# Shorter start, layer-boundary norm sums and final scaling: load order, pre-added squares, moved row sums, gain applied early, batched output

A Trainium2 kernel in raw Bass, reviewed for correctness before it was run.

## The reference

~~~python
import jax, jax.numpy as jnp
from jax import lax
import numpy as np
D_MODEL = 2048
BATCH = 1
SEQ = 256
DEPTH = 2
D_MIX = D_MODEL
GLA_HEADS = 6
GLA_DK = 64
GLA_DV = 128
GLA_GATE_RANK = 16
GLA_GATE_TEMP = 16.0
GLA_CHUNK = 64
GLA_WIDTH = GLA_HEADS * GLA_DV
MLA_HEADS = 6
MLA_Q_LORA = 384
MLA_KV_LORA = 256
MLA_NOPE = 128
MLA_ROPE = 64
MLA_DV = 128
MLA_WIDTH = MLA_HEADS * MLA_DV
ROPE_THETA = 10000.0
Q_BLOCK = 128
CONV_CH = D_MIX - GLA_WIDTH - MLA_WIDTH
CONV_K = 3
EPS = 1e-6
IN_SPLIT_SIZES = (
    GLA_HEADS * GLA_DK,
    GLA_HEADS * GLA_DK,
    GLA_WIDTH,
    2 * GLA_GATE_RANK,
    MLA_Q_LORA,
    MLA_KV_LORA,
    MLA_ROPE,
    CONV_CH,
    CONV_CH,
    CONV_CH,
    D_MIX,
)
IN_DIM = sum(IN_SPLIT_SIZES)
kernel_name = "bidir_hybrid_gla_mla_shortconv_adaln"
def rms_norm(x, g):
    xf = x.astype(jnp.float32)
    y = xf * lax.rsqrt(jnp.mean(xf * xf, axis=-1, keepdims=True) + EPS)
    return (y * g.astype(jnp.float32)).astype(x.dtype)
def rope(x, cos, sin):
    x1, x2 = jnp.split(x.astype(jnp.float32), 2, axis=-1)
    out = jnp.concatenate([x1 * cos - x2 * sin, x2 * cos + x1 * sin], axis=-1)
    return out.astype(x.dtype)
def gla_chunked(q, k, v, log_a, strict):
    bsz, s, h, dk = q.shape
    dv = v.shape[-1]
    n = s // GLA_CHUNK
    def to_chunks(t):
        return t.reshape(bsz, n, GLA_CHUNK, h, t.shape[-1]).transpose(0, 3, 1, 2, 4).astype(jnp.float32)
    q, k, v, g = to_chunks(q), to_chunks(k), to_chunks(v), to_chunks(log_a)
    b = jnp.cumsum(g, axis=3)
    b_last = b[:, :, :, -1:, :]
    q_dec = q * jnp.exp(b)
    k_inv = k * jnp.exp(-b)
    k_to_end = k * jnp.exp(b_last - b)
    scores = jnp.einsum('bhncd,bhnjd->bhncj', q_dec, k_inv)
    mask = jnp.tril(jnp.ones((GLA_CHUNK, GLA_CHUNK), dtype=bool), k=-1 if strict else 0)
    o_intra = jnp.einsum('bhncj,bhnje->bhnce', jnp.where(mask, scores, 0.0), v)
    chunk_kv = jnp.einsum('bhncd,bhnce->bhnde', k_to_end, v)
    chunk_decay = jnp.exp(b_last[:, :, :, 0, :])
    def step(state, inp):
        decay, kv = inp
        return decay[..., None] * state + kv, state
    init = jnp.zeros((bsz, h, dk, dv), jnp.float32)
    _, s_before = lax.scan(step, init, (jnp.moveaxis(chunk_decay, 2, 0), jnp.moveaxis(chunk_kv, 2, 0)))
    s_before = jnp.moveaxis(s_before, 0, 2)
    o = o_intra + jnp.einsum('bhncd,bhnde->bhnce', q_dec, s_before)
    return o.transpose(0, 2, 3, 1, 4).reshape(bsz, s, h, dv)
def mla_attention(q_nope, q_rope, k_nope, k_rope, v):
    bsz, s, h, _ = q_nope.shape
    nb = s // Q_BLOCK
    scale = (MLA_NOPE + MLA_ROPE) ** -0.5
    def blocks(t):
        return t.reshape(bsz, nb, Q_BLOCK, *t.shape[2:]).swapaxes(0, 1)
    def attend(qb):
        qn, qr = qb
        sc = jnp.einsum('bqhd,bkhd->bhqk', qn, k_nope) + jnp.einsum('bqhr,bkr->bhqk', qr, k_rope)
        p = jax.nn.softmax(sc.astype(jnp.float32) * scale, axis=-1).astype(v.dtype)
        return jnp.einsum('bhqk,bkhd->bqhd', p, v)
    o = lax.map(attend, (blocks(q_nope), blocks(q_rope)))
    return o.swapaxes(0, 1).reshape(bsz, s, h * v.shape[-1])
def hybrid_layer(x, c_act, cos, sin, ada_w, ada_b, norm_g, w_in,
                 gla_wg_f, gla_bg_f, gla_wg_b, gla_bg_b, gla_norm_g,
                 mla_q_norm_g, mla_kv_norm_g, mla_w_uq, mla_w_ukv, mla_out_g,
                 conv_w, conv_out_g, w_out):
    bsz, s, _ = x.shape
    shift, scale, gate = jnp.split(c_act @ ada_w + ada_b, 3, axis=-1)
    h = rms_norm(x, norm_g) * (1.0 + scale[:, None, :]) + shift[:, None, :]
    proj = h @ w_in
    split_idx = [int(i) for i in np.cumsum(IN_SPLIT_SIZES)[:-1]]
    (gq, gk, gv, g_lr, mq, mkv, mkr, cb, cc, cx, z) = jnp.split(proj, split_idx, axis=-1)
    q = gq.reshape(bsz, s, GLA_HEADS, GLA_DK) * (GLA_DK ** -0.5)
    k = gk.reshape(bsz, s, GLA_HEADS, GLA_DK)
    v = gv.reshape(bsz, s, GLA_HEADS, GLA_DV)
    lr_f, lr_b = jnp.split(g_lr, 2, axis=-1)
    la_f = jax.nn.log_sigmoid((lr_f @ gla_wg_f + gla_bg_f).astype(jnp.float32)) / GLA_GATE_TEMP
    la_b = jax.nn.log_sigmoid((lr_b @ gla_wg_b + gla_bg_b).astype(jnp.float32)) / GLA_GATE_TEMP
    la_f = la_f.reshape(bsz, s, GLA_HEADS, GLA_DK)
    la_b = la_b.reshape(bsz, s, GLA_HEADS, GLA_DK)
    o_fwd = gla_chunked(q, k, v, la_f, strict=False)
    o_bwd = jnp.flip(gla_chunked(jnp.flip(q, 1), jnp.flip(k, 1), jnp.flip(v, 1), jnp.flip(la_b, 1), strict=True), 1)
    o_gla = rms_norm((o_fwd + o_bwd).astype(x.dtype), gla_norm_g).reshape(bsz, s, GLA_WIDTH)
    cq = rms_norm(mq, mla_q_norm_g)
    qm = (cq @ mla_w_uq).reshape(bsz, s, MLA_HEADS, MLA_NOPE + MLA_ROPE)
    q_nope, q_rope = qm[..., :MLA_NOPE], rope(qm[..., MLA_NOPE:], cos[:, :, None, :], sin[:, :, None, :])
    ckv = rms_norm(mkv, mla_kv_norm_g)
    kv = (ckv @ mla_w_ukv).reshape(bsz, s, MLA_HEADS, MLA_NOPE + MLA_DV)
    k_nope, v_m = kv[..., :MLA_NOPE], kv[..., MLA_NOPE:]
    k_rope = rope(mkr, cos, sin)
    o_mla = rms_norm(mla_attention(q_nope, q_rope, k_nope, k_rope, v_m), mla_out_g)
    u = cc * cx
    up = jnp.pad(u, ((0, 0), (1, 1), (0, 0)))
    conv = up[:, :-2] * conv_w[0] + up[:, 1:-1] * conv_w[1] + up[:, 2:] * conv_w[2]
    o_conv = rms_norm(cb * conv, conv_out_g)
    y = jnp.concatenate([o_gla, o_mla, o_conv], axis=-1) * jax.nn.silu(z)
    return x + gate[:, None, :] * (y @ w_out)
def setup_inputs(seed: int = 0) -> dict:
    key = jax.random.key(seed)
    ks = jax.random.split(key, 24)
    f32 = jnp.float32
    def nrm(k, shape, std):
        return std * jax.random.normal(k, shape, f32)
    def gain(k, shape):
        return 1.0 + 0.1 * jax.random.normal(k, shape, f32)
    L = DEPTH
    offsets = jax.random.randint(ks[2], (BATCH, 1), 0, 1024, dtype=jnp.int32)
    positions = offsets + jnp.arange(SEQ, dtype=jnp.int32)[None, :]
    return {
        "x": nrm(ks[0], (BATCH, SEQ, D_MODEL), 1.0),
        "c": nrm(ks[1], (BATCH, D_MODEL), 1.0),
        "positions": positions,
        "ada_w": nrm(ks[3], (L, D_MODEL, 3 * D_MODEL), 0.5 * D_MODEL ** -0.5),
        "ada_b": nrm(ks[4], (L, 3 * D_MODEL), 0.02),
        "norm_g": gain(ks[5], (L, D_MODEL)),
        "w_in": nrm(ks[6], (L, D_MODEL, IN_DIM), D_MODEL ** -0.5),
        "gla_wg_f": nrm(ks[7], (L, GLA_GATE_RANK, GLA_HEADS * GLA_DK), GLA_GATE_RANK ** -0.5),
        "gla_bg_f": nrm(ks[8], (L, GLA_HEADS * GLA_DK), 0.1),
        "gla_wg_b": nrm(ks[9], (L, GLA_GATE_RANK, GLA_HEADS * GLA_DK), GLA_GATE_RANK ** -0.5),
        "gla_bg_b": nrm(ks[10], (L, GLA_HEADS * GLA_DK), 0.1),
        "gla_norm_g": gain(ks[11], (L, GLA_DV)),
        "mla_q_norm_g": gain(ks[12], (L, MLA_Q_LORA)),
        "mla_kv_norm_g": gain(ks[13], (L, MLA_KV_LORA)),
        "mla_w_uq": nrm(ks[14], (L, MLA_Q_LORA, MLA_HEADS * (MLA_NOPE + MLA_ROPE)), MLA_Q_LORA ** -0.5),
        "mla_w_ukv": nrm(ks[15], (L, MLA_KV_LORA, MLA_HEADS * (MLA_NOPE + MLA_DV)), MLA_KV_LORA ** -0.5),
        "mla_out_g": gain(ks[16], (L, MLA_WIDTH)),
        "conv_w": nrm(ks[17], (L, CONV_K, CONV_CH), CONV_K ** -0.5),
        "conv_out_g": gain(ks[18], (L, CONV_CH)),
        "w_out": nrm(ks[19], (L, D_MIX, D_MODEL), D_MIX ** -0.5),
        "final_g": gain(ks[20], (D_MODEL,)),
    }
def reference(x, c, positions, ada_w, ada_b, norm_g, w_in,
              gla_wg_f, gla_bg_f, gla_wg_b, gla_bg_b, gla_norm_g,
              mla_q_norm_g, mla_kv_norm_g, mla_w_uq, mla_w_ukv, mla_out_g,
              conv_w, conv_out_g, w_out, final_g):
    inv_freq = ROPE_THETA ** (-jnp.arange(0, MLA_ROPE, 2, dtype=jnp.float32) / MLA_ROPE)
    ang = positions.astype(jnp.float32)[..., None] * inv_freq
    cos, sin = jnp.cos(ang), jnp.sin(ang)
    c_act = jax.nn.silu(c)
    h = x
    for l in range(DEPTH):
        h = hybrid_layer(h, c_act, cos, sin, ada_w[l], ada_b[l], norm_g[l], w_in[l],
                         gla_wg_f[l], gla_bg_f[l], gla_wg_b[l], gla_bg_b[l], gla_norm_g[l],
                         mla_q_norm_g[l], mla_kv_norm_g[l], mla_w_uq[l], mla_w_ukv[l], mla_out_g[l],
                         conv_w[l], conv_out_g[l], w_out[l])
    return rms_norm(h, final_g)
_drawn_inputs = setup_inputs
def setup_inputs(seed=0):
    import zlib
    import numpy as np
    out = dict(_drawn_inputs(seed))
    spreads = {}
    factors = {'gla_bg_f': 8.0,
     'gla_bg_b': 8.0,
     'gla_norm_g': 3.239,
     'mla_q_norm_g': 8.0,
     'mla_kv_norm_g': 3.119,
     'mla_out_g': 3.348,
     'conv_out_g': 3.967}
    for name, (base, spread) in spreads.items():
        noise = np.random.default_rng([zlib.crc32(name.encode()), seed]).standard_normal(out[name].shape)
        drawn = base * np.exp(spread * noise) if base else spread * noise
        out[name] = __import__('jax').numpy.asarray(drawn.astype(out[name].dtype))
    for name, factor in factors.items():
        out[name] = (out[name] * factor).astype(out[name].dtype)
    return out
~~~

## The kernel before

This version passed the check below.

Parts that the change does not touch are left out, as marked.

~~~python
from contextlib import ExitStack
import concourse.bass as bass
from concourse import mybir
P = 128
D = 2048
T = 256
DEPTH = 2
KT = D // P
HEADS = 6
PAIRS = HEADS // 2
DK = 64
CH = 64
NCH = T // CH
RANK = 16
QL, KVL = 384, 256
CONVT = 4
EPS = 1e-6
ROWS = 4
RING, SPLIT = 4, 3
AHEAD = 2
WIDE = 512
ADA_GROUPS = 3 * D // WIDE
SM_SCALE = (128 + 64) ** -0.5
GROUPS = (
# ... lines 25 to 31 left out
GROUP_AT = {g[0]: n for n, g in enumerate(GROUPS)}
NG = len(GROUPS)
SIDE = 4
CHUNKS = [(n, k) for k in range(4) for n in range(SIDE)] + [
    (n, k) for n, g in enumerate(GROUPS) if n >= SIDE for k in range(g[3])]
NC = len(CHUNKS)
FIRST_CHUNK = {g: min(i for i, (n, _) in enumerate(CHUNKS) if GROUPS[n][0] == g) for g in GROUP_AT}
LAST_CHUNK = {g: max(i for i, (n, _) in enumerate(CHUNKS) if GROUPS[n][0] == g) for g in GROUP_AT}
SIZES = [P * GROUPS[n][1] * GROUPS[n][2] for n, _ in CHUNKS]
STREAM_AT = [sum(SIZES[:i]) for i in range(NC + 1)]
Y_ORDER = [0, 1, 2, 3, 12, 13, 14, 15, 4, 5, 6, 7, 8, 9, 10, 11]
C_NORM, C_ADAB, C_BGF, C_BGB, C_GLAG, C_QG, C_KVG, C_MLAG, C_CW, C_CG = (
    0, 16, 64, 67, 70, 71, 74, 76, 82, 94)
SMALL = 98
K_ONES, K_ID, K_MF, K_MB, K_SCAN, K_SEL, K_SIGN, K_FREQ, K_EPS = 0, 128, 256, 512, 768, 1024, 1025, 1026, 1027
CONST = 1028
GATES_AT = LAST_CHUNK["gv0"]
GLA_AT = GATES_AT + 2
GLA_STEPS = 5
GLA_OUT = 5
GLAN_AT = GLA_AT + GLA_STEPS * (PAIRS - 1) + GLA_OUT + 1
CONVN_AT = LAST_CHUNK["conv3"] + 2
MLA_AT = LAST_CHUNK["vm1"] + 2
MLAN_AT = MLA_AT + HEADS + 3
PP_GROUPS = [g[0] for g in GROUPS if g[0] not in ("gq", "gk")]
LAT_AT = SIDE * 4
N_X, N_LAT, N_GLA, N_CONV, N_MLA, A_LAYER = 0, 1, 2, 5, 6, 7
NORMS = DEPTH * A_LAYER + 1
MAGIC = 1.5 * 2.0 ** 23
TWO_PI = (6.28125, 2029 / 2.0 ** 20, 6.283185307179586 - 6.28125 - 2029 / 2.0 ** 20)
# ... lines 62 to 71 left out
def h_due(l, c):
    return l == 0 and c in (3, 7, 11)
def startup(l, c):
    return l == 0 and c < 16
def groups_ended(l, c):
    if c < 0 or h_due(l, c):
        return range(0)
    return range(ada_before(l, c) // 4, ada_before(l, c + 1) // 4)
ADA_FIRST = [0]
for _l in range(DEPTH):
    ADA_FIRST.append(ADA_FIRST[-1] + 4 * len(ada_plan(_l)))
LOADS = []
for _l in range(DEPTH):
    LOADS += [("a", ADA_FIRST[_l] + n) for n in range(ada_before(_l, 0))]
    if _l == 0:
        LOADS += [("w", n) for n in range(AHEAD)]
    for _c in range(NC):
        LOADS += [("w", _l * NC + _c + AHEAD)] if _l * NC + _c + AHEAD < DEPTH * NC else []
        if _c + 1 < NC:
            LOADS += [("a", ADA_FIRST[_l] + n) for n in range(ada_before(_l, _c), ada_before(_l, _c + 1))]
PLACE = {key: i for i, key in enumerate(LOADS)}
def build(nc, xT, cT, posr, wstream, adastream, wg, small, finalg, const, out):
    F32, F32R, I32 = mybir.dt.float32, mybir.dt.float32r, mybir.dt.int32
    ALU, ACT, AX = mybir.AluOpType, mybir.ActivationFunctionType, mybir.AxisListType
    with ExitStack() as ctx:
        def sb(name, shape, dt=F32):
            return ctx.enter_context(nc.sbuf_tensor(name, shape, dt))
        def bank(name):
            return ctx.enter_context(nc.psum_tensor(name, [P, 512], F32))
        sems = {}
        def sem(name):
            if name not in sems:
                sems[name] = ctx.enter_context(nc.semaphore(name))
            return sems[name]
        x = sb("x", [P, KT, T])
        a_hi = sb("a_hi", [P, KT, T], F32R)
        a_lo = sb("a_lo", [P, KT, T], F32R)
        o = sb("o", [P, KT, T])
# ... lines 110 to 175 left out
        def gbanks(l, name):
            n = pp_no(l, name)
            return pp[2 * (n % 2)], pp[2 * (n % 2) + 1]
        def p(l, col, n=1):
            return par[:, l, col:col + n]
        ADA = [(l, g, k) for q in range(DEPTH) for l, g in ada_plan(q) for k in range(4)]
# ... lines 182 to 188 left out
        def _(sp):
            sp.dma_start(ct[:, :], cT).then_inc(sem("c_in"), 16)
            sp.dma_start(kst[:, :], const).then_inc(sem("const_in"), 16)
            sp.dma_start(pos_i[:, :], posr.partition_broadcast(P)).then_inc(sem("pos_in"), 16)
            sp.dma_start(par[:, :, :], small).then_inc(sem("par_in"), 16)
            for i, (kind, n) in enumerate(LOADS):
                if i >= RING:
                    before, m = LOADS[i - RING]
                    if before == "a":
                        sp.wait_ge(sem("ada_used"), m + 1)
                    else:
                        sp.wait_ge(sem("lo_ready"), m + 1)
                if kind == "a":
                    l, g, k = ADA[n]
                    src, cols = adastream[l, g, k], ROWS * WIDE
                else:
                    l, c = divmod(n, NC)
                    cols = GROUPS[CHUNKS[c][0]][1] * GROUPS[CHUNKS[c][0]][2]
                    src = wstream[l, STREAM_AT[c]:STREAM_AT[c + 1]].rearrange("(p n) -> p n", p=P)
                sp.dma_start(ring[:, i % RING, 0:cols], src).then_inc(sem(f"ring_in{i % RING}"), 16)
                if i == RING - 1:
                    sp.dma_start(x[:, :, :], xT).then_inc(sem("x_in"), 16)
                    sp.dma_start(wgs[DK:P, :, :], wg).then_inc(sem("wg_in"), 16)
                    sp.dma_start(fing[:, :], finalg).then_inc(sem("fin_in"), 16)
            for t in range(KT):
                sp.wait_ge(sem("final_ready"), t + 1)
                sp.dma_start(out[:, t, :], o[:, t, :]).then_inc(sem("out_done"), 16)
            sp.wait_ge(sem("out_done"), 16 * KT)
        @block.gpsimd
        def _(pool):
            pool.memset(cz[:, :, :], 0.0).then_inc(sem("cz_zero"), 1)
            pool.memset(st[:, :, :, :], 0.0).then_inc(sem("st_zero"), 1)
            pool.memset(u[:, :], 0.0).then_inc(sem("u_zero"), 1)
            def squares(tiles, ready, first):
                for i, t in enumerate(tiles):
                    n = first + i
                    if n >= 4:
                        pool.wait_ge(sem("osq_used"), n - 3)
                    pool.wait_ge(*ready(i))
                    pool.tensor_tensor(sqo[:, n % 4, :], o[:, t, :], o[:, t, :], ALU.mult
                                       ).then_inc(sem("osq_ready"), 1)
            def gate_z(l, i):
                for j in range(2):
                    pool.wait_ge(sem("silu_ready"), 8 * l + 2 * i + j + 1)
                    t = Y_ORDER[4 * i + 2 * j]
                    if i == 0:
                        pool.wait_ge(sem("onorm_gla"), 3 * (l + 1))
                    elif i == 1:
                        pool.wait_ge(sem("onorm_conv"), 4 * (l + 1))
                    else:
                        pool.wait_ge(sem("onorm_mla"), 6 * (l + 1))
                    pool.tensor_tensor(o[:, t:t + 2, :], o[:, t:t + 2, :],
                                       sz[:, j, :].rearrange("p (a b) -> p a b", a=2), ALU.mult
                                       ).then_inc(sem("y_ready"), 1)
            for l in range(DEPTH):
                for pr in range(PAIRS):
                    m = PAIRS * l + pr
                    key = o[:, 2 * pr + 1:2 * pr + 2, :].to_broadcast([P, 2, T])
                    pool.wait_ge(sem("expb_ready"), 2 * m + 2)
                    pool.tensor_tensor(e_k[:, :, :], key, e_k[:, :, :], ALU.mult).then_inc(sem("kinv_ready"), 1)
                    pool.wait_ge(sem("expe_ready"), m + 1)
                    pool.tensor_tensor(e_e[:, :, :], key, e_e[:, :, :], ALU.mult).then_inc(sem("kend_ready"), 1)
                squares(range(0, 6), lambda i: (sem("o_gla"), 6 * l + i + 1), 16 * l)
                squares(range(12, 16), lambda i: (sem("o_conv"), 4 * l + i + 1), 16 * l + 6)
                gate_z(l, 0)
                squares(range(6, 12), lambda i: (sem("o_mla"), 6 * l + i + 1), 16 * l + 10)
                for i in range(1, 4):
                    gate_z(l, i)
        @block.scalar
        def _(act):
            A = act.activation
            def split_hi(n):
                g, _ = CHUNKS[n % NC]
                cols = GROUPS[g][1] * GROUPS[g][2]
                landed(act, "w", n)
                if n >= SPLIT:
                    act.wait_ge(sem("chunk_done"), n - SPLIT + 1)
                A(w_hi[:, n % SPLIT, 0:cols], ring[:, slot("w", n), 0:cols], ACT.Identity
                  ).then_inc(sem("hi_ready"), 1)
            def ada_rows(m):
                act.wait_ge(sem("ada_used"), 4 * m + 4)
                if m >= 1:
                    act.wait_ge(sem("ada_turned"), m)
                A(arow[:, :], pa[:, :], ACT.Identity).then_inc(sem("arow_ready"), 1)
            def root(bk, norm, lo, hi, width):
                A(rs[:, norm, lo:hi], bk[:, lo:hi], ACT.Sqrt, bias=eps, scale=1.0 / width
                  ).then_inc(sem("root_ready"), 1)
            def h_hi(l, t):
                act.wait_ge(sem("hmul_ready"), 16 * l + t + 1)
                if t == 0 and l > 0:
                    act.wait_ge(sem("chunk_done"), chunk_no(l, 0))
                if t % 4 == 0:
                    act.wait_ge(sem("shift_ready"), 4 * l + t // 4 + 1)
                A(a_hi[:, t, :], tmp[:, t % 4, :], ACT.Identity, bias=acol[:, l, t:t + 1]
                  ).then_inc(sem("ahi_ready"), 1)
            def square_x(m):
                if m >= 16:
                    act.wait_ge(sem("x_ready"), m - 15)
                if m >= 4:
                    act.wait_ge(sem("xsq_used"), m - 3)
                A(sqx[:, m % 4, :], x[:, m % 16, :], ACT.Square).then_inc(sem("xsq_ready"), 1)
            def y_hi(l, part):
                act.wait_ge(sem("chunk_done"), chunk_no(l, FIRST_CHUNK["z3"] + part) + 1)
                for t in (4 * part, 4 * part + 2):
                    act.wait_ge(sem("y_ready"), 8 * l + t // 2 + 1)
                    copy(a_hi[:, t:t + 2, :], o[:, Y_ORDER[t]:Y_ORDER[t] + 2, :], "yhi_ready")
            def copy(dst, src, done):
                A(dst, src, ACT.Identity).then_inc(sem(done), 1)
            act.wait_ge(sem("c_in"), 16)
            act.wait_ge(sem("cz_zero"), 1)
            A(cz[:, :, 0], ct[:, :], ACT.Silu).then_inc(sem("cz_ready"), 1)
            ada_rows(0)
            act.wait_ge(sem("angle_ready"), 2)
            A(rope_cos[:, :], ang[:, 0:T], ACT.Sin).then_inc(sem("trig"), 1)
            A(rope_sin[:, :], ang[:, T:2 * T], ACT.Sin).then_inc(sem("trig"), 1)
            act.wait_ge(sem("x_in"), 16)
            act.wait_ge(sem("const_in"), 16)
            for m in range(16):
                square_x(m)
            act.wait_ge(sem("xsq_used"), 16)
            root(ps, N_X, 0, 2, D)
            for l in range(DEPTH):
                for m in range(1 if l == 0 else 0, ada_before(l, 0) // 4):
                    ada_rows(ADA_FIRST[l] // 4 + m)
                for t in range(4):
                    h_hi(l, t)
                if l == 0:
                    for n in range(AHEAD):
                        split_hi(n)
                for c, (g, k) in enumerate(CHUNKS):
                    n = chunk_no(l, c)
                    if n + AHEAD < DEPTH * NC:
                        split_hi(n + AHEAD)
                    if l > 0 and c % 4 == 2 and c < 12:
                        for t in range(c + 2, c + 6):
                            h_hi(l, t)
                    name = GROUPS[g][0]
                    gn = l * NG + g
                    i = int(name[-1]) if name[-1].isdigit() else 0
                    if k == GROUPS[g][3] - 1:
                        act.wait_ge(sem("chunk_done"), n + 1)
# ... lines 330 to 365 left out
                    if c == LAT_AT:
                        act.wait_ge(sem("lat_ready"), 3 * (l + 1))
                        for i in range(5):
                            if i == 4:
                                act.wait_ge(sem("latsq_used"), 5 * l + 1)
                            A(sqx[:, i % 4, :], lat[:, i, :], ACT.Square).then_inc(sem("latsq_ready"), 1)
                        act.wait_ge(sem("latsq_used"), 5 * l + 5)
                        root(pn, A_LAYER * l + N_LAT, 0, 2, QL)
# ... lines 374 to 389 left out
                    if 0 <= h < HEADS:
# ... lines 391 to 393 left out
                        for q in range(2):
                            A(prob[:, q, :], ps[:, q * T:q * T + T], ACT.Exp, bias=nmx[:, q:q + 1],
                              scale=SM_SCALE, accum_out=rsum[:, q:q + 1]).then_inc(sem("exp_ready"), 1)
                    if c == GATES_AT:
                        act.wait_ge(sem("gx_ready"), 6 * (l + 1))
                        A(gt, cs[:, :, :].rearrange("p a b -> p (a b)"), ACT.Abs).then_inc(sem("abs_ready"), 1)
                        act.wait_ge(sem("abs_ready"), l + 1)
                        A(gt, gt, ACT.Exp, scale=-1.0).then_inc(sem("eabs_ready"), 1)
                        act.wait_ge(sem("eabs_ready"), l + 1)
                        A(gt, gt, ACT.Ln, bias=1.0).then_inc(sem("ln_ready"), 1)
                    for pr in range(PAIRS):
                        s0 = GLA_AT + GLA_STEPS * pr
                        m = PAIRS * l + pr
                        if c == s0:
# ... lines 408 to 410 left out
                            both = cs[:, 2 * pr:2 * pr + 2, :]
                            A(e_q[:, :, :], both, ACT.Exp, scale=1 / 16).then_inc(sem("expb_ready"), 1)
                            A(e_k[:, :, :], both, ACT.Exp, scale=-1 / 16).then_inc(sem("expb_ready"), 1)
                            act.wait_ge(sem("bdiff_ready"), 2 * m + 2)
                            A(e_e[:, :, :], e_e[:, :, :], ACT.Exp, scale=1 / 16).then_inc(sem("expe_ready"), 1)
                        if c == s0 + 3:
                            act.wait_ge(sem("keT_psum"), m + 1)
# ... lines 418 to 424 left out
                    for pr in range(PAIRS):
                        if c == GLAN_AT + pr:
                            act.wait_ge(sem("osq_used"), 16 * l + 2 + 2 * pr)
                            root((pt, ps, pt)[pr], A_LAYER * l + N_GLA + pr, 0, 4, P)
                    if c == CONVN_AT:
                        act.wait_ge(sem("osq_used"), 16 * l + 10)
                        root(pn, A_LAYER * l + N_CONV, 0, 2, CONVT * P)
                    if c == MLAN_AT:
                        act.wait_ge(sem("osq_used"), 16 * l + 16)
                        root(pn, A_LAYER * l + N_MLA, 0, 2, HEADS * P)
                    part = c - FIRST_CHUNK["z3"] - 1
                    if 0 <= part < 3:
                        y_hi(l, part)
                    if part == 2:
                        y_hi(l, 3)
                    if name[:3] == "out" and k == 3:
                        for j in range(4):
                            square_x(16 * (l + 1) + 4 * i + j)
                    if c + 1 < NC:
                        for m in range(ada_before(l, c) // 4, ada_before(l, c + 1) // 4):
                            ada_rows(ADA_FIRST[l] // 4 + m)
                    if h_due(l, c):
                        for t in range(c + 1, c + 5):
                            h_hi(l, t)
                act.wait_ge(sem("xsq_used"), 16 * (l + 2))
                root(ps, A_LAYER * (l + 1), 0, 2, D)
        @block.tensor
        def _(pe):
            def ada_chunk(n):
                l, g, k = ADA[n]
                landed(pe, "a", n)
                if k == 0 and n >= 4:
                    pe.wait_ge(sem("ada_biased"), n // 4)
                for r in range(ROWS):
                    mm = pe.matmul(pa[32 * r:32 * r + 32, :], cz[:, ROWS * k + r, :],
                                   ring[:, slot("a", n), r * WIDE:(r + 1) * WIDE],
                                   start=(k == 0), stop=(k == 3))
                mm.then_inc(sem("ada_used"), 1)
            def ada_turn(m):
                pe.wait_ge(sem("arow_ready"), m + 1)
                for j in range(4):
                    mm = pe.matmul(pa[:, j:j + 1], arow[:, j * P:(j + 1) * P], kst[:, K_SEL:K_SEL + 1],
                                   start=True, stop=True)
                mm.then_inc(sem("ada_turned"), 1)
            def token_sums(bk, col, slot4, first, last, opens=True):
                for tt in range(2):
                    mm = pe.matmul(bk[:, col + tt:col + tt + 1], sqx[:, slot4, tt * P:(tt + 1) * P], ones[:, 0:1],
                                   start=first and opens and tt == 0, stop=last, skip_group_check=True)
                return mm
            def spread(bk, norm, cols):
                pe.wait_ge(sem("rinv_ready"), norm + 1)
                for j in range(cols):
                    mm = pe.matmul(bk[:, j * P:(j + 1) * P], rinv[:, norm, j:j + 1].to_broadcast([P, P]), ident,
                                   start=True, stop=True)
                mm.then_inc(sem("spread_done"), 1)
            def xsum(m):
                pe.wait_ge(sem("xsq_ready"), m + 1)
                token_sums(ps, 0, m % 4, m % 16 == 0, m % 16 == 15).then_inc(sem("xsq_used"), 1)
            def wait_evacuated(n):
                l, g = divmod(n, len(PP_GROUPS))
                name = PP_GROUPS[g]
                i = int(name[-1]) if name[-1].isdigit() else 0
                if name == "latq":
                    pe.wait_ge(sem("lat_ready"), 3 * l + 2)
                elif name == "latkv":
                    pe.wait_ge(sem("lat_ready"), 3 * l + 3)
                elif name[:2] == "uq":
# ... lines 492 to 502 left out
                else:
                    pe.wait_ge(sem("x_ready"), 16 * l + 4 * i + 4)
            def weight_chunk(l, c):
                g, k = CHUNKS[c]
# ... lines 507 to 517 left out
                for r in range(kt):
# ... lines 519 to 533 left out
                    else:
                        for j in range(cols // P):
# ... lines 536 to 538 left out
                            pe.matmul(to, hi_j, ah, start=first and opens_bank(name, j), stop=False,
                                      skip_group_check=True)
                            pe.matmul(to, hi_j, al, start=False, stop=False, skip_group_check=True)
                            mm = pe.matmul(to, lo_j, ah, start=False, stop=last, skip_group_check=True)
                mm.then_inc(sem("chunk_done"), 1)
            def kv(bk, col, d, n, hh, pr):
                r = (n % 2) * CH
                h = 2 * pr + hh
                return pe.matmul(bk[hh * DK:(hh + 1) * DK, col * P:(col + 1) * P],
                                 keT[r:r + CH, d * 2 + n // 2, hh * DK:(hh + 1) * DK],
                                 gv[r:r + CH, n // 2, h * P:(h + 1) * P], start=True, stop=True)
            def osums(bk, n0, count):
                for i in range(count):
                    pe.wait_ge(sem("osq_ready"), n0 + i + 1)
                    each = count == 2
                    token_sums(bk, 2 * i if each else 0, (n0 + i) % 4, each or i == 0, each or i == count - 1, i == 0
                               ).then_inc(sem("osq_used"), 1)
            pe.wait_ge(sem("const_in"), 16)
            pe.wait_ge(sem("cz_ready"), 1)
            for l in range(DEPTH):
                for n in range(ada_before(l, 0)):
                    if l == 0 or n >= 2:
                        ada_chunk(ADA_FIRST[l] + n)
                    if l == 0 and n == 7:
                        for m in range(16):
                            xsum(m)
                        pe.wait_ge(sem("wg_in"), 16)
                    if n == (7 if l == 0 else 2):
                        spread(ps, A_LAYER * l, 2)
                    if n % 4 == 3:
                        ada_turn((ADA_FIRST[l] + n) // 4)
                for c, (g, k) in enumerate(CHUNKS):
                    name = GROUPS[g][0]
                    weight_chunk(l, c)
                    if c == LAT_AT:
                        pe.wait_ge(sem("gqk_ready"), 6 * (l + 1))
                        for i in range(5):
                            pe.wait_ge(sem("latsq_ready"), 5 * l + i + 1)
                            token_sums(pn, 2 * (i // 3), i % 4, i in (0, 3), i in (2, 4), i == 0
                                       ).then_inc(sem("latsq_used"), 1)
                    if c == LAT_AT + 1:
                        spread(pn, A_LAYER * l + N_LAT, 4)
                    h = c - MLA_AT - 2
                    if 0 <= h < HEADS:
                        pe.wait_ge(sem("probT_ready"), HEADS * l + h + 1)
                        if h > 0:
                            pe.wait_ge(sem("o_mla"), HEADS * l + h)
                        else:
                            pe.wait_ge(sem("onorm_conv"), 4 * (l + 1))
                        for kt in range(2):
                            mm = pe.matmul(pn[:, 0:T], vm[:, kt, h * P:(h + 1) * P],
                                           probT[:, kt * T:(kt + 1) * T], start=(kt == 0), stop=(kt == 1))
                        mm.then_inc(sem("pv_done"), 1)
                    h = c - MLA_AT - 1
                    if 0 <= h < HEADS:
# ... lines 594 to 598 left out
                        for kt in range(2):
                            for q in range(2):
                                mm = pe.transpose(pt[:, kt * T + q * P:kt * T + (q + 1) * P],
                                                  prob[:, q, kt * P:(kt + 1) * P], ident)
                        mm.then_inc(sem("prob_used"), 1)
                    h = c - MLA_AT
                    if 0 <= h < HEADS:
# ... lines 606 to 613 left out
                            pe.wait_ge(sem("exp_ready"), 2 * (HEADS * l + h))
                        r = (h % 2) * DK
                        for q in range(2):
                            to = ps[:, q * T:(q + 1) * T]
                            pe.matmul(to, o[:, 6 + h, q * P:(q + 1) * P], kn[:, h, :], start=True, stop=False)
                            mm = pe.matmul(to, qr[r:r + DK, h // 2, q * P:(q + 1) * P], kr[r:r + DK, :],
                                           start=False, stop=True)
                        mm.then_inc(sem("score_ready"), 1)
                    if c == GATES_AT - 1:
                        pe.wait_ge(sem("lr_ready"), l + 1)
                        pe.wait_ge(sem("latn_ready"), 5 * (l + 1))
                        for pr in range(PAIRS):
                            for d in range(2):
                                mm = pe.matmul((ps, pt, pn)[pr][:, d * T:(d + 1) * T],
                                               wgs[DK:P, l, d * QL + pr * P:d * QL + (pr + 1) * P], lrT[DK:P, :],
                                               start=True, stop=True)
                        mm.then_inc(sem("gate_psum"), 1)
                    for pr in range(PAIRS):
                        s0 = GLA_AT + GLA_STEPS * pr
                        m = PAIRS * l + pr
                        if c == s0 + 2:
# ... lines 635 to 639 left out
                            for hh in range(2):
                                rows = slice(hh * DK, (hh + 1) * DK)
                                for d in range(2):
                                    for tt in range(2):
                                        tok = slice(tt * P, (tt + 1) * P)
                                        mm = pe.matmul((ps, pt)[hh][:, (d * 2 + tt) * P:(d * 2 + tt + 1) * P],
                                                       e_k[rows, d, tok], e_q[rows, d, tok], start=True, stop=True)
                                mm.then_inc(sem("gscore_ready"), 1)
                        if c == s0 + 3:
                            pe.wait_ge(sem("kend_ready"), m + 1)
                            pe.wait_ge(sem("st_ready"), 4 * m + 4)
                            for d in range(2):
                                for tt in range(2):
                                    mm = pe.transpose(pt[:, (d * 2 + tt) * P:(d * 2 + tt + 1) * P],
                                                      e_e[:, d, tt * P:(tt + 1) * P], ident)
                            mm.then_inc(sem("keT_psum"), 1)
                        if c == s0 + 4:
                            pe.wait_ge(sem("keT_ready"), m + 1)
# ... lines 658 to 661 left out
                            for col, (d, n) in enumerate([(0, 1), (1, 3), (1, 1)]):
                                for hh in range(2):
                                    mm = kv(pt, col, d, n, hh, pr)
                            mm.then_inc(sem("kv_done"), 1)
                        if c == s0 + GLA_OUT:
                            pe.wait_ge(sem("sta_ready"), 6 * m + 6)
                            for hh in range(2):
# ... lines 669 to 674 left out
                                for d in range(2):
                                    for i in range(3):
                                        n = i + 1 if d == 0 else 2 - i
                                        mm = pe.matmul(bk[:, n * CH:(n + 1) * CH], sta[rows, d, i, :],
                                                       e_q[rows, d, n * CH:(n + 1) * CH], start=False,
                                                       stop=(d == 1 and i == 2), skip_group_check=True)
                            mm.then_inc(sem("pair_done"), 1)
                    for pr in range(PAIRS):
                        if c == GLAN_AT + pr:
# ... lines 684 to 691 left out
                        if c == GLAN_AT + pr + 1:
                            spread((pt, ps, pt)[pr], A_LAYER * l + N_GLA + pr, 4)
                    if c == CONVN_AT:
                        pe.wait_ge(sem("o_gla"), HEADS * (l + 1))
                        osums(pn, 16 * l + 6, 4)
                    if c == CONVN_AT + 1:
                        spread(pn, A_LAYER * l + N_CONV, 2)
                    if c == MLAN_AT:
                        pe.wait_ge(sem("o_mla"), HEADS * (l + 1))
                        osums(pn, 16 * l + 10, 6)
                    if c == MLAN_AT + 1:
                        spread(pn, A_LAYER * l + N_MLA, 2)
                    if c + 1 == NC and l + 1 < DEPTH:
                        for n in range(2):
                            ada_chunk(ADA_FIRST[l + 1] + n)
                    if name[:3] == "out" and k == 3:
                        if name == "out0":
                            pe.wait_ge(sem("exp_ready"), 2 * HEADS * (l + 1))
                        for j in range(4):
                            xsum(16 * (l + 1) + 4 * int(name[3]) + j)
                    for m in groups_ended(l, c - 1):
                        ada_turn(ADA_FIRST[l] // 4 + m)
                    if c + 1 < NC:
                        for n in range(ada_before(l, c), ada_before(l, c + 1)):
                            ada_chunk(ADA_FIRST[l] + n)
                    if h_due(l, c):
                        ada_turn(ADA_FIRST[l] // 4 + ada_before(l, c + 1) // 4 - 1)
            spread(ps, A_LAYER * DEPTH, 2)
        @block.vector
        def _(dve):
# ... lines 722 to 728 left out
            def settle():
                own(told["last"])
            def split_lo(n):
                l, c = divmod(n, NC)
                cols = GROUPS[CHUNKS[c][0]][1] * GROUPS[CHUNKS[c][0]][2]
# ... lines 734 to 775 left out
            dve.wait_ge(sem("pos_in"), 16)
            def chain(ins):
                tell(ins, "setup")
                own("setup")
# ... lines 780 to 782 left out
            chain(dve.tensor_scalar(turns[:, 0:T], ang[:, 0:T], 0.15915494309189535, 0.25, ALU.mult, ALU.add))
            chain(dve.tensor_scalar(turns[:, T:2 * T], ang[:, 0:T], 0.15915494309189535, None, ALU.mult))
            chain(dve.tensor_scalar(turns[:, :], turns[:, :], MAGIC, None, ALU.add))
            chain(dve.tensor_scalar(turns[:, :], turns[:, :], MAGIC, None, ALU.subtract))
            for part in TWO_PI:
                chain(dve.scalar_tensor_tensor(ang[:, :], turns[:, :], -part, ang[:, :], ALU.mult, ALU.add))
            chain(dve.tensor_scalar(ang[:, 0:T], ang[:, 0:T], 1.5707963267948966, None, ALU.add))
            tell(dve.tensor_scalar(ang[:, 0:T], ang[:, 0:T], 3.1415925, -3.1415925, ALU.min, ALU.max),
                 "angle_ready")
            tell(dve.tensor_scalar(ang[:, T:2 * T], ang[:, T:2 * T], 3.1415925, -3.1415925, ALU.min, ALU.max),
                 "angle_ready")
            dve.wait_ge(sem("trig"), 2)
            chain(dve.tensor_scalar(rope_sin[:, :], rope_sin[:, :], kst[:, K_SIGN:K_SIGN + 1], None, ALU.mult))
            dve.wait_ge(sem("par_in"), 16)
            dve.wait_ge(sem("x_in"), 16)
            dve.wait_ge(sem("fin_in"), 16)
            dve.wait_ge(sem("u_zero"), 1)
            dve.wait_ge(sem("st_zero"), 1)
            ada_bias(0)
            invert(N_X, 2)
            spread(N_X)
            tell(dve.tensor_copy(rstd[:, :], ps[:, 0:T]), "rstd_ready")
            for l in range(DEPTH):
                if l == 0:
                    ada_bias(1)
                h_part(l, 0)
                if l == 0:
                    for n in range(AHEAD):
                        split_lo(n)
                for m in range(ada_before(l, 0) // 4):
                    if l > 0:
                        ada_bias(ADA_FIRST[l] // 4 + m)
                for c, (g, k) in enumerate(CHUNKS):
                    n = chunk_no(l, c)
                    if n + AHEAD < DEPTH * NC:
                        split_lo(n + AHEAD)
                    for m in groups_ended(l, c - (1 if startup(l, c) else 2)):
                        ada_bias(ADA_FIRST[l] // 4 + m)
                    if l > 0 and c % 4 == 2 and c < 12:
                        h_part(l, c // 4 + 1)
                    name = GROUPS[g][0]
# ... lines 824 to 971 left out
                    if c == MLAN_AT + 1:
                        spread(A_LAYER * l + N_MLA)
                        for i in range(6):
                            tell(dve.scalar_tensor_tensor(o[:, 6 + i, :], o[:, 6 + i, :], p(l, C_MLAG + i),
                                                          pn[:, 0:T], ALU.mult, ALU.mult), "onorm_mla")
                    part = c - FIRST_CHUNK["z3"] - 1
                    for q in ([part, 3] if part == 2 else [part] if 0 <= part < 2 else []):
                        for t in (4 * q, 4 * q + 2):
                            dve.wait_ge(sem("yhi_ready"), 8 * l + t // 2 + 1)
                            tell(dve.tensor_tensor(a_lo[:, t:t + 2, :], o[:, Y_ORDER[t]:Y_ORDER[t] + 2, :],
                                                   a_hi[:, t:t + 2, :], ALU.subtract), "ylo_ready")
                    if h_due(l, c):
                        ada_bias(ADA_FIRST[l] // 4 + ada_before(l, c + 1) // 4 - 1)
                        h_part(l, c // 4 + 1)
                invert(A_LAYER * (l + 1), 2)
                spread(A_LAYER * (l + 1))
                tell(dve.tensor_copy(rstd[:, :], ps[:, 0:T]), "rstd_ready")
            own("rstd_ready")
            for t in range(KT):
                tell(dve.scalar_tensor_tensor(o[:, t, :], x[:, t, :], fing[:, t:t + 1], rstd[:, :],
                                              ALU.mult, ALU.mult), "final_ready")
def pack_stream(w_in, w_out, w_uq, w_ukv):
    import numpy as np
    at = np.cumsum([0, 384, 384, 768, 32, 384, 256, 64, 512, 512, 512, 2048])
    gq, gk, gv, lr, mq, mkv, mkr, cb, cc, cx, z = (np.arange(a, b) for a, b in zip(at[:-1], at[1:]))
    small_tile = -np.ones(P, int)
    small_tile[0:64], small_tile[64:80], small_tile[96:112] = mkr, lr[0:16], lr[16:32]
    head = lambda h, w: np.arange(w * h, w * (h + 1))
    cols = {"latq": np.concatenate([small_tile, mq]), "latkv": mkv, "gq": gq, "gk": gk}
    for i in range(3):
# ... lines 1002 to 1024 left out
def kernel(**inputs):
# ... lines 1026 to 1073 left out
    aps = {n: nc.dram_tensor(n, v.shape, _mybir.dt.from_np(v.dtype), kind="ExternalInput").ap()
           for n, v in arrays.items()}
    out = nc.dram_tensor("out", (P, KT, T), _mybir.dt.float32, kind="ExternalOutput").ap()
# ... lines 1077 to 1080 left out
~~~

## The change

The change removes waiting at the start, at the layer boundary and at the end. The first weight chunk is loaded and split earlier, while `wg` and `finalg` are loaded later. The input norm squares all of `x` into the idle `o`, folds 16 tiles to 4 on the vector engine and sums only those 4 on the tensor engine.

At each layer's end GPSIMD adds pairs of squared tiles, so three of the four groups need two sums instead of four, and their sums run behind the next group's first chunk. The final gain is applied on the scalar engine as output groups finish, which leaves four wide multiplies by `rstd` and four output DMAs.

~~~diff
--- before.py
+++ after.py
@@ -83,14 +83,17 @@
 LOADS = []
 for _l in range(DEPTH):
     LOADS += [("a", ADA_FIRST[_l] + n) for n in range(ada_before(_l, 0))]
     if _l == 0:
-        LOADS += [("w", n) for n in range(AHEAD)]
+        LOADS.insert(6, ("w", 0))
+        LOADS += [("w", n) for n in range(1, AHEAD)]
     for _c in range(NC):
         LOADS += [("w", _l * NC + _c + AHEAD)] if _l * NC + _c + AHEAD < DEPTH * NC else []
         if _c + 1 < NC:
             LOADS += [("a", ADA_FIRST[_l] + n) for n in range(ada_before(_l, _c), ada_before(_l, _c + 1))]
 PLACE = {key: i for i, key in enumerate(LOADS)}
+def XSUMS(l, i):
+    return 4 + 10 * l + 2 * i + 2 * (i == 4)
 def build(nc, xT, cT, posr, wstream, adastream, wg, small, finalg, const, out):
     F32, F32R, I32 = mybir.dt.float32, mybir.dt.float32r, mybir.dt.int32
     ALU, ACT, AX = mybir.AluOpType, mybir.ActivationFunctionType, mybir.AxisListType
     with ExitStack() as ctx:
@@ -207,14 +210,15 @@
                     src = wstream[l, STREAM_AT[c]:STREAM_AT[c + 1]].rearrange("(p n) -> p n", p=P)
                 sp.dma_start(ring[:, i % RING, 0:cols], src).then_inc(sem(f"ring_in{i % RING}"), 16)
                 if i == RING - 1:
                     sp.dma_start(x[:, :, :], xT).then_inc(sem("x_in"), 16)
+                if i == 32:
                     sp.dma_start(wgs[DK:P, :, :], wg).then_inc(sem("wg_in"), 16)
                     sp.dma_start(fing[:, :], finalg).then_inc(sem("fin_in"), 16)
-            for t in range(KT):
-                sp.wait_ge(sem("final_ready"), t + 1)
-                sp.dma_start(out[:, t, :], o[:, t, :]).then_inc(sem("out_done"), 16)
-            sp.wait_ge(sem("out_done"), 16 * KT)
+            for q in range(4):
+                sp.wait_ge(sem("final_ready"), q + 1)
+                sp.dma_start(out[:, 4 * q:4 * q + 4, :], o[:, 4 * q:4 * q + 4, :]).then_inc(sem("out_done"), 16)
+            sp.wait_ge(sem("out_done"), 16 * 4)
         @block.gpsimd
         def _(pool):
             pool.memset(cz[:, :, :], 0.0).then_inc(sem("cz_zero"), 1)
             pool.memset(st[:, :, :, :], 0.0).then_inc(sem("st_zero"), 1)
@@ -253,8 +257,12 @@
                 gate_z(l, 0)
                 squares(range(6, 12), lambda i: (sem("o_mla"), 6 * l + i + 1), 16 * l + 10)
                 for i in range(1, 4):
                     gate_z(l, i)
+                for i in range(3):
+                    pool.wait_ge(sem("xsq_ready"), 16 * l + 4 * i + 4)
+                    pool.tensor_tensor(sqx[:, 0:2, :], sqx[:, 0:2, :], sqx[:, 2:4, :], ALU.add
+                                       ).then_inc(sem("xpair_ready"), 1)
         @block.scalar
         def _(act):
             A = act.activation
             def split_hi(n):
@@ -280,14 +288,18 @@
                 if t % 4 == 0:
                     act.wait_ge(sem("shift_ready"), 4 * l + t // 4 + 1)
                 A(a_hi[:, t, :], tmp[:, t % 4, :], ACT.Identity, bias=acol[:, l, t:t + 1]
                   ).then_inc(sem("ahi_ready"), 1)
-            def square_x(m):
-                if m >= 16:
-                    act.wait_ge(sem("x_ready"), m - 15)
-                if m >= 4:
-                    act.wait_ge(sem("xsq_used"), m - 3)
-                A(sqx[:, m % 4, :], x[:, m % 16, :], ACT.Square).then_inc(sem("xsq_ready"), 1)
+            def square_x(l, i):
+                if i:
+                    act.wait_ge(sem("xsq_used"), XSUMS(l, i))
+                for j in range(4):
+                    act.wait_ge(sem("x_ready"), 16 * l + 4 * i + j + 1)
+                    A(sqx[:, j, :], x[:, 4 * i + j, :], ACT.Square).then_inc(sem("xsq_ready"), 1)
+            def gain(i):
+                act.wait_ge(sem("fin_in"), 16)
+                for t in range(4 * i, 4 * i + 4):
+                    A(o[:, t, :], x[:, t, :], ACT.Identity, scale=fing[:, t:t + 1]).then_inc(sem("gained"), 1)
             def y_hi(l, part):
                 act.wait_ge(sem("chunk_done"), chunk_no(l, FIRST_CHUNK["z3"] + part) + 1)
                 for t in (4 * part, 4 * part + 2):
                     act.wait_ge(sem("y_ready"), 8 * l + t // 2 + 1)
@@ -302,19 +314,21 @@
             A(rope_cos[:, :], ang[:, 0:T], ACT.Sin).then_inc(sem("trig"), 1)
             A(rope_sin[:, :], ang[:, T:2 * T], ACT.Sin).then_inc(sem("trig"), 1)
             act.wait_ge(sem("x_in"), 16)
             act.wait_ge(sem("const_in"), 16)
-            for m in range(16):
-                square_x(m)
-            act.wait_ge(sem("xsq_used"), 16)
+            for q in range(2):
+                A(o[:, 8 * q:8 * q + 8, :], x[:, 8 * q:8 * q + 8, :], ACT.Square).then_inc(sem("x0sq_ready"), 1)
+            act.wait_ge(sem("xsq_used"), 4)
             root(ps, N_X, 0, 2, D)
             for l in range(DEPTH):
+                if l == 0:
+                    split_hi(0)
                 for m in range(1 if l == 0 else 0, ada_before(l, 0) // 4):
                     ada_rows(ADA_FIRST[l] // 4 + m)
                 for t in range(4):
                     h_hi(l, t)
                 if l == 0:
-                    for n in range(AHEAD):
+                    for n in range(1, AHEAD):
                         split_hi(n)
                 for c, (g, k) in enumerate(CHUNKS):
                     n = chunk_no(l, c)
                     if n + AHEAD < DEPTH * NC:
@@ -437,18 +451,21 @@
                         y_hi(l, part)
                     if part == 2:
                         y_hi(l, 3)
                     if name[:3] == "out" and k == 3:
-                        for j in range(4):
-                            square_x(16 * (l + 1) + 4 * i + j)
+                        square_x(l, i)
+                        if l + 1 == DEPTH and i < 3:
+                            gain(i)
                     if c + 1 < NC:
                         for m in range(ada_before(l, c) // 4, ada_before(l, c + 1) // 4):
                             ada_rows(ADA_FIRST[l] // 4 + m)
                     if h_due(l, c):
                         for t in range(c + 1, c + 5):
                             h_hi(l, t)
-                act.wait_ge(sem("xsq_used"), 16 * (l + 2))
+                act.wait_ge(sem("xsq_used"), XSUMS(l, 4))
                 root(ps, A_LAYER * (l + 1), 0, 2, D)
+                if l + 1 == DEPTH:
+                    gain(3)
         @block.tensor
         def _(pe):
             def ada_chunk(n):
                 l, g, k = ADA[n]
@@ -465,22 +482,27 @@
                 for j in range(4):
                     mm = pe.matmul(pa[:, j:j + 1], arow[:, j * P:(j + 1) * P], kst[:, K_SEL:K_SEL + 1],
                                    start=True, stop=True)
                 mm.then_inc(sem("ada_turned"), 1)
-            def token_sums(bk, col, slot4, first, last, opens=True):
+            def token_sums(bk, col, squares, first, last, opens=True):
                 for tt in range(2):
-                    mm = pe.matmul(bk[:, col + tt:col + tt + 1], sqx[:, slot4, tt * P:(tt + 1) * P], ones[:, 0:1],
+                    mm = pe.matmul(bk[:, col + tt:col + tt + 1], squares[:, tt * P:(tt + 1) * P], ones[:, 0:1],
                                    start=first and opens and tt == 0, stop=last, skip_group_check=True)
                 return mm
             def spread(bk, norm, cols):
                 pe.wait_ge(sem("rinv_ready"), norm + 1)
                 for j in range(cols):
                     mm = pe.matmul(bk[:, j * P:(j + 1) * P], rinv[:, norm, j:j + 1].to_broadcast([P, P]), ident,
                                    start=True, stop=True)
                 mm.then_inc(sem("spread_done"), 1)
-            def xsum(m):
-                pe.wait_ge(sem("xsq_ready"), m + 1)
-                token_sums(ps, 0, m % 4, m % 16 == 0, m % 16 == 15).then_inc(sem("xsq_used"), 1)
+            def xsum(l, i):
+                for j in range(2 if i < 3 else 4):
+                    if i < 3:
+                        pe.wait_ge(sem("xpair_ready"), 3 * l + i + 1)
+                    else:
+                        pe.wait_ge(sem("xsq_ready"), 16 * l + 12 + j + 1)
+                    token_sums(ps, 0, sqx[:, j, :], i == 0 and j == 0, i == 3 and j == 3
+                               ).then_inc(sem("xsq_used"), 1)
             def wait_evacuated(n):
                 l, g = divmod(n, len(PP_GROUPS))
                 name = PP_GROUPS[g]
                 i = int(name[-1]) if name[-1].isdigit() else 0
@@ -550,21 +572,21 @@
             def osums(bk, n0, count):
                 for i in range(count):
                     pe.wait_ge(sem("osq_ready"), n0 + i + 1)
                     each = count == 2
-                    token_sums(bk, 2 * i if each else 0, (n0 + i) % 4, each or i == 0, each or i == count - 1, i == 0
+                    token_sums(bk, 2 * i if each else 0, sqo[:, (n0 + i) % 4, :], each or i == 0, each or i == count - 1, i == 0
                                ).then_inc(sem("osq_used"), 1)
             pe.wait_ge(sem("const_in"), 16)
             pe.wait_ge(sem("cz_ready"), 1)
             for l in range(DEPTH):
                 for n in range(ada_before(l, 0)):
                     if l == 0 or n >= 2:
                         ada_chunk(ADA_FIRST[l] + n)
-                    if l == 0 and n == 7:
-                        for m in range(16):
-                            xsum(m)
-                        pe.wait_ge(sem("wg_in"), 16)
-                    if n == (7 if l == 0 else 2):
+                    if l == 0 and n == 5:
+                        pe.wait_ge(sem("x0_ready"), 1)
+                        for j in range(4):
+                            token_sums(ps, 0, o[:, j, :], j == 0, j == 3).then_inc(sem("xsq_used"), 1)
+                    if n == (6 if l == 0 else 2):
                         spread(ps, A_LAYER * l, 2)
                     if n % 4 == 3:
                         ada_turn((ADA_FIRST[l] + n) // 4)
                 for c, (g, k) in enumerate(CHUNKS):
@@ -573,9 +595,9 @@
                     if c == LAT_AT:
                         pe.wait_ge(sem("gqk_ready"), 6 * (l + 1))
                         for i in range(5):
                             pe.wait_ge(sem("latsq_ready"), 5 * l + i + 1)
-                            token_sums(pn, 2 * (i // 3), i % 4, i in (0, 3), i in (2, 4), i == 0
+                            token_sums(pn, 2 * (i // 3), sqx[:, i % 4, :], i in (0, 3), i in (2, 4), i == 0
                                        ).then_inc(sem("latsq_used"), 1)
                     if c == LAT_AT + 1:
                         spread(pn, A_LAYER * l + N_LAT, 4)
                     h = c - MLA_AT - 2
@@ -619,8 +641,9 @@
                             mm = pe.matmul(to, qr[r:r + DK, h // 2, q * P:(q + 1) * P], kr[r:r + DK, :],
                                            start=False, stop=True)
                         mm.then_inc(sem("score_ready"), 1)
                     if c == GATES_AT - 1:
+                        pe.wait_ge(sem("wg_in"), 16)
                         pe.wait_ge(sem("lr_ready"), l + 1)
                         pe.wait_ge(sem("latn_ready"), 5 * (l + 1))
                         for pr in range(PAIRS):
                             for d in range(2):
@@ -703,13 +726,14 @@
                         spread(pn, A_LAYER * l + N_MLA, 2)
                     if c + 1 == NC and l + 1 < DEPTH:
                         for n in range(2):
                             ada_chunk(ADA_FIRST[l + 1] + n)
-                    if name[:3] == "out" and k == 3:
-                        if name == "out0":
+                    if name in ("out1", "out2", "out3") and k == 0:
+                        if name == "out1":
                             pe.wait_ge(sem("exp_ready"), 2 * HEADS * (l + 1))
-                        for j in range(4):
-                            xsum(16 * (l + 1) + 4 * int(name[3]) + j)
+                        xsum(l, int(name[3]) - 1)
+                    if c + 1 == NC:
+                        xsum(l, 3)
                     for m in groups_ended(l, c - 1):
                         ada_turn(ADA_FIRST[l] // 4 + m)
                     if c + 1 < NC:
                         for n in range(ada_before(l, c), ada_before(l, c + 1)):
@@ -794,21 +818,24 @@
             dve.wait_ge(sem("trig"), 2)
             chain(dve.tensor_scalar(rope_sin[:, :], rope_sin[:, :], kst[:, K_SIGN:K_SIGN + 1], None, ALU.mult))
             dve.wait_ge(sem("par_in"), 16)
             dve.wait_ge(sem("x_in"), 16)
-            dve.wait_ge(sem("fin_in"), 16)
             dve.wait_ge(sem("u_zero"), 1)
             dve.wait_ge(sem("st_zero"), 1)
             ada_bias(0)
+            dve.wait_ge(sem("x0sq_ready"), 2)
+            chain(dve.tensor_tensor(o[:, 0:8, :], o[:, 0:8, :], o[:, 8:16, :], ALU.add))
+            tell(dve.tensor_tensor(o[:, 0:4, :], o[:, 0:4, :], o[:, 4:8, :], ALU.add), "x0_ready")
             invert(N_X, 2)
             spread(N_X)
             tell(dve.tensor_copy(rstd[:, :], ps[:, 0:T]), "rstd_ready")
             for l in range(DEPTH):
                 if l == 0:
+                    split_lo(0)
                     ada_bias(1)
                 h_part(l, 0)
                 if l == 0:
-                    for n in range(AHEAD):
+                    for n in range(1, AHEAD):
                         split_lo(n)
                 for m in range(ada_before(l, 0) // 4):
                     if l > 0:
                         ada_bias(ADA_FIRST[l] // 4 + m)
@@ -986,11 +1013,13 @@
                 invert(A_LAYER * (l + 1), 2)
                 spread(A_LAYER * (l + 1))
                 tell(dve.tensor_copy(rstd[:, :], ps[:, 0:T]), "rstd_ready")
             own("rstd_ready")
-            for t in range(KT):
-                tell(dve.scalar_tensor_tensor(o[:, t, :], x[:, t, :], fing[:, t:t + 1], rstd[:, :],
-                                              ALU.mult, ALU.mult), "final_ready")
+            for q in range(4):
+                four = slice(4 * q, 4 * q + 4)
+                dve.wait_ge(sem("gained"), 4 * q + 4)
+                tell(dve.tensor_tensor(o[:, four, :], o[:, four, :],
+                                       rstd[:, :].unsqueeze(1).to_broadcast([P, 4, T]), ALU.mult), "final_ready")
 def pack_stream(w_in, w_out, w_uq, w_ukv):
     import numpy as np
     at = np.cumsum([0, 384, 384, 768, 32, 384, 256, 64, 512, 512, 512, 2048])
     gq, gk, gv, lr, mq, mkv, mkr, cb, cc, cx, z = (np.arange(a, b) for a, b in zip(at[:-1], at[1:]))
~~~

## The check

The check is the build for the chip, then a run in the instruction-level simulator with its race detector on. The run must end, and the outputs must be finite and agree with the reference within bounds. The ways it can end:

A. it passes
B. a data race: two accesses to the same memory (SBUF, PSUM or DRAM) that nothing orders, a PSUM bank conflict among them
C. a semaphore race: a wait that different increments can meet, or an increment or clear that is not ordered with a wait and can change what the wait sees
D. deadlock or hang: instructions wait on each other for ever, whether the build finds the cycle, the simulator stops, or the run times out
E. NaN or inf turns up in an output or on the way
F. wrong values: finite, but they differ from the reference by more than the check allows
G. a read of memory that was never written or still holds another tile's data, or an access out of bounds
H. the build refuses the kernel: no space, an operand or instruction that the hardware rules do not allow, or a check of the builder such as low-precision accumulation
I. the chip stops the program with an error

## The review, before the run

**Ring order.** The old head a0..a7, w0, w1 becomes a0..a5, w0, a6, a7, w1.
- Load 6 (w0) waits for a2, load 7 for a3, load 8 for a4 and load 9 for a5.
- Load 10 (w2) waits for `lo_ready` 1. `split_lo(0)` now runs before `ada_bias(1)`, and `split_hi(0)` before `ada_rows(1)`.
- `split_hi(0)` needs only load 6. `ada_rows(1)` then needs a7, which needs a4 used, and a4 needs `ada_biased` 1. There is no cycle.
- Slots and landing counts appear to come from `PLACE`; the helper is not shown.

**Start.**
- The tensor engine stops after a5 on `x0_ready`. The vector engine gets there after `ada_bias(0)`, whose turn was issued after a3.
- The scalar engine's `x0sq_ready` needs only `ada_used` 4, `angle_ready`, `x_in` and `const_in`.
- `xsq_used` reaches 4, the root runs, and `spread` after a6 follows `rinv_ready`. The bank `ps` therefore passes from tensor to scalar and back to tensor in order.
- The open accumulation in `pa` is in another bank.
- The first fold ends in `chain`, which waits on itself before the second fold reads `o[:, 4:8]`.

**`o` as scratch.** The vector engine's reads come before `x0_ready`. The tensor engine's reads come before every `chunk_done`, and later writers of `o` follow chunks. If the vector engine's start-up scratch shared this memory, that engine's own use of it would be finished by `angle_ready`.

**Late small loads.** `i == 32` falls near chunk 7 at about three loads per chunk. `wg_in` is now waited on at `GATES_AT - 1`, past chunk 16, and `fin_in` is waited on inside `gain`. By then the in-order loader has issued both.

**Counts.**
- `xsq_used` rises by 4 at the start, then 2+2+2+4 = 10 per layer. `XSUMS(l, 4)` = 14 + 10l and `XSUMS(l, 1..3)` = 6, 8, 10 + 10l, all exact.
- `xsq_ready` now rises 16 per layer from zero. The pool waits for 16l+4, +8, +12; the tensor engine waits for 16l+13..16.
- `xpair_ready` rises 3 per layer, `gained` reaches 16, `final_ready` reaches 4 and `out_done` reaches 64. All match their waits.

**`sqx` reuse.** The chain is scalar write, pool add (`xpair_ready`), tensor read (`xsq_used`), then the next scalar write. This also orders the pool's read of slots 2 and 3. At `i == 0` there is no new wait, but the scalar engine has already waited for `latsq_used`, for `osq_used` 16l+16 and for the previous layer's `XSUMS(l, 4)`. The old `osums` read `sqx` while the pool wrote `sqo`, and that version passed, so the two names must share memory. Those same waits cover that sharing.

**Deadlock at the boundary.** `xsum(l, 0)` moves from after out0 k3 to after out1 k0, so the tensor engine waits later than before. The square it needs depends on out0 k3 and `x_ready`, not on later tensor work. The pool finishes `gate_z(l, 3)` before its adds, and the out chunks need that anyway. Nothing else takes `ps` between the sums.

**Early gain into `o`.** This deserves the least trust, because the scalar engine overwrites `o[:, 0:4]` while output chunks still run. Those chunks read `a_hi` and `a_lo`, not `o`. The scalar engine's own `y_hi` reads precede. The vector engine's `a_lo` reads end in `ylo_ready`, which an out chunk must wait for; out0 k3 covers the last tiles, and the scalar engine waits for its `chunk_done`. Pool writes are ordered by `y_ready`. `square_x` has already waited for all four `x_ready` counts of the group.

**Operands and numerics.** `o` and the squares serve as fp32 matmul operands elsewhere. A per-partition `scale` is legal on ScalarE. The middle-dimension broadcast resembles the existing `key` broadcast. No tensor is added, so space is unchanged. The sums are only regrouped in fp32: tiles 0+2 and 1+3 for three groups, four singles for the last. Every tile is counted once.

What remains is unseen code: a forgotten wait on an old `xsq_used` value, or an alias of `o`.

Chances: A 0.84, B 0.05, C 0.01, D 0.04, E 0.01, F 0.02, G 0.01, H 0.02, I 0.00.

Forecast: A.

## The result

The version passed the check.

## Why

The pass is the evidence. The version before also passed, so the untouched code carries over. No run with a part left out is shown, so every slip below is not run.

**Late small loads.** `wg` and `finalg` now follow load 32.
- Load 10 is w2, and it waits for `lo_ready` 1 because load 6 is w0.
- Had the vector engine kept `dve.wait_ge(sem("fin_in"), 16)` in its setup, that wait would precede `ada_bias(0)`. Chunk a4 waits for `ada_biased` 1 and load 8 waits for a4, so the loader would stop at load 8 while the vector engine waited for a load behind 32.
- The old `wg_in` wait among the first ada chunks would have closed a similar ring.
- Both waits moved. `wg_in` is now waited on at `GATES_AT - 1`. That chunk is at least 17, because `latn_ready` is waited on there and the latent `spread` is issued at `LAT_AT + 1`.
- Three `h_due` turns imply at least 12 ada loads before w14. w17 therefore sits at index 25 + 12 = 37 or later, beyond 32.

**`sqx` at the boundary.** The chain is scalar square, pool add, tensor sum, then the next scalar square.
- The pool waits for `xsq_ready` 16l + 4i + 4. The tensor engine waits for `xpair_ready` 3l + i + 1.
- The next squares wait for `XSUMS(l, i)`: 6, 8 and 10 + 10l. The root waits for 14 + 10l.
- `xsq_used` rises by 4, then by 2 + 2 + 2 + 4 per layer, so each wait means exactly the earlier sums.
- A root wait two counts lower would let the scalar engine read `ps` before the last two sums. The waits before the next squares are backed by the scalar engine's `chunk_done` wait, because the tensor engine runs each sum before the last chunk of the next group.

**Open sum in `ps`.** The sum spans several output chunks. Only `i == 0 and j == 0` opens it. By the Trainium skill's "PSUM — Partial Sum Buffer", an opening matmul clears the whole bank's written bits in the quadrants it writes. An opening on every `j == 0` would have dropped earlier groups and given wrong values.

**Gain into `o`.** `gain(0)` follows the `chunk_done` wait for out0's last chunk.
- That chunk uses the last `a_hi` and `a_lo` tiles, which were made from `o`, so the readers of `o` are finished.
- `gained` reaches 4, 8, 12 and 16 in the order the vector engine waits.
- Gaining before out0 ended could have raced the vector engine's `a_lo` subtraction.

**Start.** `x0sq_ready` 2 orders the squares before the folds, and `chain` puts a wait between the two folds. `x0_ready` orders the folds before the four tensor sums. The tiles add up to 16, each once. `ps` passes from tensor to scalar through `xsq_used` 4.

**Boundary order.** The tensor engine issues `xsum(l, 0)` after out1's first chunk. It needs the squares of out0, added in pairs by the pool, and those need out0's last chunk and `x_ready`. No later tensor work is required.

**Output.** Four `final_ready` counts feed four DMAs, and `out_done` ends at 64.

**Not settled.** The `ylo_ready` waits inside `weight_chunk`, any alias of `o`, the declarations of `sqx` and `sqo`, and the `landed` helper stand in left-out lines. The pass shows they are adequate, not how. It also gives no figure for time saved.

## On a chip

The simulator pass does not show the accuracy of the ScalarE square root on a chip, whose generation budget is loose by the Trainium skill's "ScalarE: Activation LUTs", though the version before used the same `root`. The two dependent vector folds rest on the wait inside `chain`, since by the Trainium skill's "VectorE: DVE Perf Modes" the pipeline drain alone does not make a same-engine read after a write safe. Whether the new order is faster is shown by nothing here.

## The review in hindsight

The forecast was right. The exact counts decided it: "`xsq_used` rises by 4 at the start, then 2+2+2+4 = 10 per layer", set against each `XSUMS` value. The walk through the early gain closed the remaining overwrite of `o` with the `chunk_done` wait for out0's last chunk.

One step was asserted rather than worked out: "`i == 32` falls near chunk 7 at about three loads per chunk". The rate depends on `ada_before`, which is left out. The freedom from deadlock at `wg_in` can be inferred from printed lines and the earlier version's pass. The latent `spread` puts `GATES_AT - 1` at chunk 17 or later, and the three `h_due` turns put w17 at load 37 or later.

The inference that `sqo` and `sqx` share memory, drawn from the old `osums` having passed, was sound and useful. It led to checking the pool's earlier squares against the new writes.

## What to carry to other kernels

When a load is moved later in a queue that waits on its consumers, find every wait for it, and prove with indices that the queue can reach the load without any work that stands behind that wait. When a semaphore's step per trip changes, recompute every wait on it over all trips, including the first trip's offset. When a dead buffer is reused as scratch, name its last reader and last writer on each engine and the wait that orders the new write after them. When a PSUM sum is spread over other work, check that one matmul alone opens the bank in the quadrants that the sum writes, and that meanwhile nothing else writes its columns and no other engine uses the bank there unordered.
